# A change to a kernel

A Trainium2 kernel in raw Bass. Each change is traced through the code before it is run; then its result is given, and at the end why.

## The inputs

From the reference program:

~~~python
D_MODEL = 1024
BATCH = 1
SEQ = 1024
DEPTH = 1
N_MIXERS = 2
POOL_EXPAND = 2
D_POOL = POOL_EXPAND * D_MODEL
POOL_WINDOWS = (2, 4, 8, 16)
N_POOL_GROUPS = len(POOL_WINDOWS)
POOL_GROUP = D_POOL // N_POOL_GROUPS
HEAD_DIM = 64
N_HEADS = D_MODEL // HEAD_DIM
N_KV = 4
HPG = N_HEADS // N_KV
D_ATT = N_HEADS * HEAD_DIM
D_KV = N_KV * HEAD_DIM
N_BRANCH = 3
CMP_BLOCK = 32
CMP_STRIDE = 16
CMP_HIDDEN = 4 * HEAD_DIM
SEL_BLOCK = 64
SEL_TOPN = 8
WINDOW = 256
Q_BLOCK = 64
NSA_SPLITS = (D_ATT, D_KV, D_KV, D_KV, D_KV, D_KV, D_KV, D_ATT, N_BRANCH * N_HEADS)
NSA_VALUE_SLOTS = (2, 4, 6)
D_NSA_IN = sum(NSA_SPLITS)
N_POOL_LAYERS = (DEPTH + N_MIXERS - 1) // N_MIXERS
N_NSA_LAYERS = DEPTH // N_MIXERS
DN_ALPHA = (2.0 * DEPTH) ** 0.25
DN_BETA = (8.0 * DEPTH) ** -0.25
LN_EPS = 1e-5
NEG_INF = -1e30
FORCE_SCORE = 1e9
DEPTH_2 = 2
GRID_W = 64
CTX_LEN = 256
N_HEADS_2 = D_MODEL // HEAD_DIM
A_KV_HEADS = 4
A_GROUPS = N_HEADS_2 // A_KV_HEADS
A_WINDOW = 128
A_BLOCK = 128
def setup_inputs(seed=0):
    out = dict(first_inputs(seed))
    for name, value in second_inputs(seed + 1).items():
        if name != "x":
            out[name + "_2"] = value
    return out
def setup_inputs(seed=0):
    import zlib
    import numpy as np
    out = dict(_drawn_inputs(seed))
    spreads = {}
    factors = {'ln_b': 2.734,
     'pool_scale': 79.561,
     'b_ada_2': 8.0,
     'a_sink_2': 44.691,
     'b_rel_bias_2': 4.474,
     'ctx_2': 2.864}
    for name, (base, spread) in spreads.items():
        noise = np.random.default_rng([zlib.crc32(name.encode()), seed]).standard_normal(out[name].shape)
        drawn = base * np.exp(spread * noise) if base else spread * noise
        out[name] = __import__('jax').numpy.asarray(drawn.astype(out[name].dtype))
    for name, factor in factors.items():
        out[name] = (out[name] * factor).astype(out[name].dtype)
    return out
~~~

## The kernel

This version passes the check below. Parts that the changes do not touch are left out, as marked.

~~~python
from collections import namedtuple
from contextlib import ExitStack
import numpy as np
import concourse.bass as bass
from concourse import mybir
F32 = mybir.dt.float32
F32R = mybir.dt.float32r
ALU = mybir.AluOpType
ACT = mybir.ActivationFunctionType
P = 128
D = 1024
S = 1024
C = 256
TC = S + C
KT = D // P
HALF = 512
UNIT = KT * P
HD = 64
HEADS = 16
PAIRS = HEADS // 2
# ... lines 21 to 25 left out
NO_MAX = 3e38
SLOTS = 4
GROUPS = 4
WINDOWS = (2, 4, 8, 16)
PAD = 16
W_SLOTS = 3
L1_UNITS = 14
L1_CHUNKS = 8 * 2 + 2 * 4 + 4 * 4
ADA_UNITS = 48
# ... lines 35 to 37 left out
A_UNIT = GROUPS * L1_UNITS + 4
AO_UNIT = A_UNIT + 20
B_UNIT = AO_UNIT + OUT_UNITS[0]
BO_UNIT = B_UNIT + 4 * PAIRS
# ... lines 42 to 48 left out
LAT_CHUNKS = [(0, HALF), (HALF, HALF)]
ALL_CHUNKS = LAT_CHUNKS + [(S, C)]
MOD_ORDER = ((2, 0, 1), (0, 2, 1))
# ... lines 52 to 57 left out
GRID = 64
ROWS = S // GRID
KEY_COL = (0, 8, 24, 32)
COL_TYPE = (0, 1, 1, 2)
KEY_ROWS, KEY_COLS = 12, 32
LAT_KEYS = KEY_ROWS * KEY_COLS
KEYS = LAT_KEYS + C
KEY_TILES = KEYS // P
TAB_R, TAB_C = 23, 63
# ... lines 67 to 70 left out
TILES = (S // P + C // P, S // P)
TILE0 = (0, PAIRS * TILES[0])
# ... lines 73 to 75 left out
STAGED = PAIRS - 2
# ... lines 77 to 86 left out
def lay_out(layer, unit, index):
    turns = ([(0, 4), (4, 4), (8, 2)], [(0, 4), (4, 4), (8, 4), (12, 4), (16, 2)])[layer]
    stages = []
    for stage in PLANS[layer]:
        row = []
        for kind, pair in stage:
            if kind == "t":
                row += [Chunk(0, kind, pair, n, None, t0, tn, 0, tn) for n, (t0, tn) in enumerate(turns)]
            else:
                spans = LAT_CHUNKS if layer == 1 and kind in "qg" else ALL_CHUNKS
                row += [Chunk(0, kind, pair, n, unit, t0, tn, 0, KT) for n, (t0, tn) in enumerate(spans)]
# ... lines 98 to 113 stand in the diff
B_CHUNK = AO_CHUNK + len(AO_CHUNKS)
B_STAGES, BO_CHUNK = lay_out(1, B_UNIT, B_CHUNK)
# ... lines 116 to 121 stand in the diff
def residual_counts():
    place, count = {}, [0, 0]
    for groups in RES:
        for i, group in enumerate(groups):
            count[i % 2] += 16 * len(group)
            place.update((c.index, (i % 2, count[i % 2])) for c in group)
    return place
RES_PLACE = residual_counts()
CHUNKS = tuple({part: sorted((c for c in row if (c.kind, c.pair) == part), key=lambda c: c.n)
                for row, stage in zip(rows, plan) for part in stage} for rows, plan in zip(STAGES, PLANS))
# ... lines 132 to 148 left out
    for row in A_STAGES + B_STAGES + [AO_CHUNKS, BO_CHUNKS]:
# ... lines 150 to 153 left out
def in_parts(row, parts):
    cost = [(c, k, c.tn * 0.00134 if c.kind != "t" else 0.11) for c in row for k in range(c.steps)]
    total, past = sum(t for _, _, t in cost), 0.0
    cut = [[] for _ in range(parts)]
    for c, k, t in cost:
        part = cut[min(parts - 1, int((past + t / 2) / total * parts))]
        past += t
        if part and part[-1][0] is c:
            part[-1] = (c, part[-1][1], k + 1)
        else:
            part.append((c, k, k + 1))
    return cut
# ... lines 166 to 174 stand in the diff
    parts, last = PARTS[0][pair], TILES[0] - 1
    times = {}
    for n, part in enumerate(parts):
        for c in ended(part):
            if c.kind in "qk" and c.n == 1:
                times[c.kind, c.pair] = tuple(min(n + d, last) for d in (1, 3, 4))
    return times
def rope_count(n):
    return n + 1 if n < 2 else 2 * n
class Chain:
    def __init__(self, eng, sem):
        self.eng, self.sem, self.base = eng, sem, 0
    def __call__(self, ins):
        ins.then_inc(self.sem, 1)
        self.base += 1
        self.eng.wait_ge(self.sem, self.base)
def build(nc, a):
    ctx = ExitStack()
    sems = {}
    def sem(name):
        sems[name] = ctx.enter_context(nc.semaphore(name))
        return sems[name]
# ... lines 197 to 206 left out
        return nc.alloc_sbuf_tensor_at(name, shape, dt, offset=where)
    w_hi = sb("w_hi", [P, W_SLOTS, UNIT], F32R)
    w_lo_at = at[0]
    w_lo = sb("w_lo", [P, W_SLOTS, UNIT], F32R)
# ... lines 211 to 216 left out
    ada = sb("ada", [P, ADA_UNITS, 2])
# ... lines 218 to 252 left out
    u_hi = sb("u_hi", [P, KT, TC], F32R)
    u_lo_at = at[0]
    u_lo = sb("u_lo", [P, KT, TC], F32R)
# ... lines 256 to 260 left out
    g_row = sb("g_row", [P, D], offset=after_u + 40960)
    b_row = sb("b_row", [P, D], offset=after_u + 45056)
# ... lines 263 to 273 left out
    y_buf = (a_y, b_y)
    y_all = sb("y_all", [P, KT, TC], offset=u_lo_at)
# ... lines 276 to 298 left out
    early = (sb("early0", [P, 2, TC], offset=after_u), sb("early1", [P, 2, S], offset=bk0_at))
# ... lines 300 to 303 left out
    def bank(n, count=1):
        return psum[:, n * HALF:(n + count) * HALF]
# ... lines 306 to 308 left out
    ps_pt = [bank(4), bank(5)]
    ps_out = bank(3)[:, HALF - P:HALF]
    ps_rows = [bank(2 * n, 2) for n in range(ROW_SLOTS)]
    ps_back = bank(4, 2)
    c_silu = [bank(2 * who, 2) for who in range(2)]
    ada_products = bank(4, 2)
    residual = [nc.dram_tensor(f"residual{n}", [KT, P, TC if n == 0 else S], F32, kind="Internal").ap()
                for n in range(2)]
    staged = [nc.dram_tensor(f"staged{n}", [STAGED, P, TC if n == 0 else S], F32, kind="Internal").ap()
              for n in range(2)]
# ... lines 319 to 324 stand in the diff
    u_first = sem("u_first")
    x_hi_done, x_split, x_scaled, c_ready = sem("x_hi_done"), sem("x_split"), sem("x_scaled"), sem("c_ready")
    u_used, m_split, g_hi_done, g_split = sem("u_used"), sem("m_split"), sem("g_hi_done"), sem("g_split")
    ln_var, ln_rstd = sem("ln_var"), sem("ln_rstd")
    ln_turned, ln_scaled, ln_norm, ln_back, ln_stored = sem("ln_turned"), sem("ln_scaled"), sem("ln_norm"), sem("ln_back"), sem("ln_stored")
    par_ready = sem("par_ready")
    mod_done, mod_split = sem("mod_done"), sem("mod_split")
    res_ready, res_stored = sem("res_ready"), sem("res_stored")
    res_loaded = [sem("res_loaded0"), sem("res_loaded1")]
    early_loaded = sem("early_loaded")
    rope_loaded, mask_loaded, rows_loaded = sem("rope_loaded"), sem("mask_loaded"), sem("rows_loaded")
    rope_turned, rope_scaled = sem("rope_turned"), sem("rope_scaled")
    rope_added, rows_hi = sem("rope_added"), sem("rows_hi")
    q_split, k_split, b_hi_done = sem("q_split"), sem("k_split"), sem("b_hi_done")
    tab_loaded, bias_ready = sem("tab_loaded"), sem("bias_ready")
    score_done, logit_done, prob_done = sem("score_done"), sem("logit_done"), sem("prob_done")
    rec_done, prob_scaled = sem("rec_done"), sem("prob_scaled")
# ... lines 342 to 347 stand in the diff
    dve_step, pool_step = sem("dve_step"), sem("pool_step")
    block = ctx.enter_context(nc.Block())
    def start_at_one(eng, ready, value, signals):
        for s in signals:
            eng.wait_ge(ready, value).then_inc(s, 1)
    def after(eng, signal, count):
        return eng.wait_ge(signal, count + 1)
    def consumed(eng, c):
        after(eng, pj_free[c.index % 2], c.index // 2 + 1)
# ... lines 357 to 385 left out
        pair, t = divmod(g - TILE0[layer], TILES[layer])
# ... lines 387 to 392 left out
    def y_spans(layer):
        return ((ALL_CHUNKS[0], ALL_CHUNKS[2], ALL_CHUNKS[1]), LAT_CHUNKS)[layer]
    def mod_count(layer, ch):
        return len(MODS[0]) * layer + KT * (MOD_ORDER[layer].index(ch) + 1)
    def load_tab(sp, j, h):
        table = a["bias_tab"][bass.ds(2 * j + h, 1)]
        runs = bass.AP(tensor=table.tensor, offset=table.offset, ap=[[TAB_C, 8], [1, 16], [1, TAB_RUN]])
        sp.dma_start(tab[h][:, 0:TAB_RUN], runs).then_inc(tab_loaded, 16)
    @block.sync
    def _(sp):
# ... lines 403 to 408 stand in the diff
            after(sp, ada_done, n)
            sp.dma_start(w_ada[:, :], a["w_ada"][n]).then_inc(ada_loaded, 16)
        for k in range(KT):
            if k < W_SLOTS:
                load_unit(k)
            sp.dma_start(act_buf[:, k, 0:S], a["x_t"][:, k, :]).then_inc(x_loaded[k], 16)
        load_ada(0)
        for g in range(GROUPS):
            for u in range(L1_UNITS + (4 if g == GROUPS - 1 else 0)):
# ... lines 418 to 422 left out
                if g == GROUPS - 1 and u == 9:
                    sp.wait_ge(g_split, 8 * GROUPS)
                    sp.dma_start(act_buf[:, :, S:TC], a["ctx_t"]).then_inc(ctx_loaded, 16)
        for dst, src in ((rope_cos, "rope_cos"), (rope_sin, "rope_sin")):
            sp.dma_start(dst[:, :], a[src]).then_inc(rope_loaded, 16)
        load_unit(A_UNIT + 2)
        def store_residual(layer, n):
            t0, tn = ALL_CHUNKS[MOD_ORDER[layer][n]] if layer == 0 else LAT_CHUNKS[n]
            sp.wait_ge(res_ready, KT * (3 * layer + n + 1))
            sp.dma_start(residual[layer][:, :, t0:t0 + tn].rearrange("k p n -> p k n"), act_buf[:, :, t0:t0 + tn]).then_inc(res_stored, 16)
        def store_y(layer, pair):
# ... lines 434 to 444 stand in the diff
                sp.dma_start(early[layer][:, o, :], residual[layer][o]).then_inc(early_loaded, 16)
        def load_res(layer, i):
            for c in RES[layer][i]:
                sp.dma_start(res[:, i % 2, c.t0:c.t0 + c.tn], residual[layer][c.pair, :, c.t0:c.t0 + c.tn]).then_inc(
                    res_loaded[i % 2], 16)
        def store_out(i):
            sp.wait_ge(out_ready, i + 1)
            sp.dma_start(a["out"][i], out_tile[:, i % OUT_SLOTS, :]).then_inc(out_stored[i % OUT_SLOTS], 16)
        def store_last():
            i = S // P - 1
            for h in range(2):
                half = slice(h * HALF, (h + 1) * HALF)
                sp.wait_ge(last_ready, h + 1)
                sp.dma_start(a["out"][i, :, half], out_tile[:, i % OUT_SLOTS, half]).then_inc(out_stored[i % OUT_SLOTS], 16)
        def load_out(layer):
# ... lines 460 to 465 stand in the diff
                    load_unit(unit + W_SLOTS)
                if done >= 0 and done + 2 < len(RES[layer]):
                    for c in RES[layer][done]:
                        consumed(sp, c)
                    load_res(layer, done + 2)
                if layer == 1 and n >= KT + 2:
                    store_out(n - KT - 2)
        for n in range(3):
            store_residual(0, n)
        load_unit(A_UNIT + 3)
        sp.wait_ge(res_stored, 16 * 3)
        sp.dma_start(a_mask[:, :], a["a_mask"]).then_inc(mask_loaded, 16)
        for n in range(A_UNIT + 4, A_UNIT + 4 + 3):
# ... lines 479 to 490 stand in the diff
        store_residual(1, 0)
        load_unit(B_UNIT + W_SLOTS)
        store_residual(1, 1)
        for n in range(B_UNIT + 1, B_UNIT + 4):
            load_unit(n + W_SLOTS)
        for j in range(PAIRS - 1):
            n = B_UNIT + 4 * (j + 1) + W_SLOTS
            load_unit(n)
            load_unit(n + 1)
            sp.wait_ge(bias_ready, (j + 1) * (2 * B_BUILDS))
# ... lines 501 to 514 stand in the diff
        store_last()
        for s in range(OUT_SLOTS):
            sp.wait_ge(out_stored[s], 16 * (S // P // OUT_SLOTS + (s == OUT_SLOTS - 1)))
        sp.wait_ge(res_stored, 16 * 5)
        sp.wait_ge(y_stored, 16 * 2 * STAGED)
    @block.gpsimd
    def _(pool):
        step = Chain(pool, pool_step)
        def split(n):
            slot = n % W_SLOTS
            pool.wait_ge(w_loaded[slot], 16 * (n // W_SLOTS + 1))
            pool.tensor_copy(w_hi[:, slot, :], w_raw[:, slot, :]).then_inc(w_hi_done, 1)
            pool.wait_ge(w_hi_done, n + 1)
            pool.tensor_tensor(w_lo[:, slot, :], w_raw[:, slot, :], w_hi[:, slot, :].bitcast(F32),
                               ALU.subtract).then_inc(w_split, 1)
        def residuals(layer, ch):
            t0, tn = ALL_CHUNKS[ch]
            for k in range(KT):
                pool.wait_ge(mod_done, mod_count(layer, ch) - KT + k + 1)
                x = act_buf[:, k, t0:t0 + tn]
                if ch == 2:
                    ins = pool.tensor_scalar(x, x, ALPHA_2, None, ALU.mult)
                else:
                    ins = pool.tensor_scalar(x, x, par[:, 4 + 6 * layer, k:k + 1], par[:, 5 + 6 * layer, k:k + 1],
                                             ALU.mult, ALU.add)
                ins.then_inc(res_ready, 1)
# ... lines 541 to 557 left out
        split(A_UNIT + 1)
        root(0, 4)
        root(0, 5)
        split(A_UNIT + 2)
        root(0, 6)
        root(0, 7)
        def rope(kind, pair):
            n, raw = ROPES.index((kind, pair)), a_raw[kind, pair]
            pool.wait_ge(rope_turned, n + 1)
            pool.tensor_tensor(a_swap[:, :], a_swap[:, :], rope_sin[:, :], ALU.mult).then_inc(rope_scaled, 1)
# ... lines 568 to 582 stand in the diff
        pool.wait_ge(rope_loaded, 16 * 2)
        for j in range(PAIRS):
# ... lines 585 to 596 stand in the diff
        for n in range(AO_UNIT + W_SLOTS, AO_UNIT + KT + W_SLOTS):
            split(n)
        for i in range(6):
            root(1, i)
            split(AO_UNIT + KT + W_SLOTS + i)
        root(1, 6)
        root(1, 7)
        split(B_UNIT + 2)
# ... lines 605 to 607 left out
        def bias_tile(j, b):
            half, kind, slot = b // 3, b % 3, b % 2
# ... lines 610 to 612 left out
            for h in range(2):
                back, tile = LAST_BIAS_USE[b]
                pool.wait_ge(logit_done, (j - back) * B_STEPS + (STEP0[1] + 2 * tile + h + 1))
                src = tab[h][:, :].rearrange("p (r c) -> p r c", c=TAB_C)
                src = src[:, r0 - KEY_ROWS + 1:r0 + 1, c0 - KEY_COLS + 1:c0 + 1][:, ::-1, ::-1]
                dst = bias[:, h, slot, 0:LAT_KEYS].rearrange("p (r c) -> p r c", c=KEY_COLS)
# ... lines 619 to 621 left out
                pool.tensor_tensor(dst, dst, rm, ALU.add).then_inc(bias_ready, 1)
# ... lines 623 to 630 left out
        for j in range(PAIRS):
            n, more = B_UNIT + 4 * (j + 1), j + 1 < PAIRS
            bias_tile(j, 2)
            if more:
                split(n + W_SLOTS)
            if not more:
                split_y(1, 0, 1)
            bias_tile(j, 3)
            if not more:
                split_y(1, 2, 3, 4)
            bias_tile(j, 4)
            if more:
# ... lines 643 to 653 stand in the diff
            pool.tensor_tensor(out, out, b_row[:, :], ALU.add).then_inc(out_ready, 1)
        for n in range(BO_UNIT + W_SLOTS, BO_UNIT + KT + W_SLOTS):
            split(n)
        pool.wait_ge(rows_loaded, 16 * 2)
        root(2, 0)
        split(BO_UNIT + KT + W_SLOTS)
        root(2, 1)
        add_row(0)
        split(BO_UNIT + KT + W_SLOTS + 1)
# ... lines 663 to 666 left out
    def _(pe):
        def product(out, w, x, first, last):
            (wh, wl), (xh, xl) = w, x
            pe.matmul(out, wh, xh, start=first, stop=False)
            pe.matmul(out, wh, xl, start=False, stop=False)
            return pe.matmul(out, wl, xh, start=False, stop=last)
# ... lines 673 to 689 left out
        def dense(c, unit, w0, xs, kts, h, low=None):
            slot, out, t = unit % W_SLOTS, pj[c % 2], slice(h * HALF, (h + 1) * HALF)
            pe.wait_ge(w_split, unit + 1)
# ... lines 693 to 698 left out
            mm.then_inc(pj_done, 1)
        def as_loaded():
            order = [(n, k) for k0 in (0, 3) for n in range(2) for k in range(k0, k0 + 3)] + [(n, k) for k in (6, 7) for n in range(2)]
            for n, k in order:
# ... lines 703 to 705 left out
                for h in range(2):
# ... lines 707 to 709 left out
                    if k == KT - 1:
                        mm.then_inc(pj_done, 1)
        as_loaded()
        for g in range(GROUPS):
            unit = g * L1_UNITS
# ... lines 715 to 742 left out
        def work(layer, part):
            for c, lo, hi in part:
                out = pj[c.index % 2]
                if lo == 0:
                    after(pe, pj_free[c.index % 2], c.index // 2)
                    if c.unit is not None:
                        pe.wait_ge(w_split, c.unit + 1)
                if c.kind == "t":
                    rows = a_raw["v", c.pair] if layer == 0 else b_vt
                    if lo == 0:
                        for v in CHUNKS[layer]["v", c.pair]:
                            consumed(pe, v)
                    for t in range(c.t0 + lo, c.t0 + hi):
                        mm = pe.transpose(out[:, (t - c.t0) * P:(t - c.t0 + 1) * P], rows[:, t * P:(t + 1) * P], ident[:, :])
                else:
                    slot = c.unit % W_SLOTS
                    for n in range(lo, hi):
                        k = c.k0 + n
                        w = slice(k * P, (k + 1) * P)
                        mm = product(out[:, 0:c.tn], (w_hi[:, slot, w], w_lo[:, slot, w]),
                                     (u_hi[:, k, c.t0:c.t0 + c.tn], u_lo[:, k, c.t0:c.t0 + c.tn]), n == 0, n == c.steps - 1)
                if hi == c.steps:
                    mm.then_inc(pj_done, 1)
        def scores(layer, g):
# ... lines 767 to 776 left out
            if layer == 0:
                spans = [(c, n, lambda k, k0=k0, n=n: k[:, k0:k0 + n]) for c, k0, n in a_tile(t)[1]]
            else:
                spans = [(0, LAT_KEYS, lambda k: b_window(k[:, 0:S], t // 4, t % 4)), (LAT_KEYS, C, lambda k: k[:, S:TC])]
            for m, (q, k) in enumerate(((qh, kh), (qh, kl), (ql, kh))):
                for c, n, keys in spans:
                    for h in range(2):
                        r = slice(h * HD, (h + 1) * HD)
                        if m == 0 and h == 1 and c == KEYS - C and g >= 3:
                            pe.wait_ge(gated, g - 2)
# ... lines 787 to 813 left out
        def outputs(layer, g):
# ... lines 815 to 817 left out
            if g:
                pe.wait_ge(gated, g)
            pe.wait_ge(logit_done, min(s + 6, STEP0[layer] + 2 * PAIRS * TILES[layer]))
# ... lines 821 to 833 left out
        def project(layer, row, n, lo=0, hi=KT):
# ... lines 835 to 889 left out
            rest_of_start(1, 3)
        def attention(layer):
            first, end = TILE0[layer], TILE0[layer] + PAIRS * TILES[layer]
            for g in range(first, end):
                pair, t, _ = steps_of(layer, g)
                if g + 1 < end:
                    scores(layer, g + 1)
# ... lines 897 to 902 stand in the diff
                            pe.wait_ge(y_split_pool, len(below))
                        work(layer, [part])
                else:
                    work(layer, PARTS[layer][pair][t])
                if g > first:
                    outputs(layer, g - 1)
# ... lines 909 to 923 stand in the diff
            whole = [c for c in OUTS[layer] if c.kind == "o"]
            for i, c in enumerate(AGAIN[layer]):
                work(layer, [(c, 0, KT)])
                if i == 0:
                    for l in whole:
                        if l.pair == KT - 1 and l.n != 1:
                            consumed(pe, l)
# ... lines 931 to 948 left out
    def _(act):
# ... lines 950 to 953 left out
        for dst, src in loads:
            act.dma_start(dst, src).then_inc(const_loaded, 16)
        def wait_chunk(c):
            act.wait_ge(pj_done, c + 1)
# ... lines 958 to 965 left out
        for g in range(GROUPS):
            for i in range(4):
# ... lines 968 to 971 left out
                for h in range(2):
                    wait_chunk(l1_chunk(g, "u", i, h))
                    src, signal = (ps_first[h], u_first) if g == 0 and i == 1 else (pj[h], pj_free[h])
                    act.activation(u_pad[i % 2][:, PAD + h * HALF:PAD + (h + 1) * HALF], src, ACT.Copy).then_inc(signal, 1)
# ... lines 976 to 988 left out
        def modulate(layer, ch, *ks):
            t0, tn = ALL_CHUNKS[ch]
            q = 6 * layer + (2 if ch == 2 else 0)
            for k in ks:
# ... lines 993 to 998 left out
                act.activation(u_hi[:, k, t0:t0 + tn], x, ACT.Identity, scale=f, bias=o).then_inc(mod_done, 1)
# ... lines 1000 to 1013 left out
        def take(layer, c):
            span, src = slice(c.t0, c.t0 + c.tn), pj[c.index % 2][:, 0:c.tn]
            if c.kind in "tpo":
                return
            act.wait_ge(pj_done, c.index + 1)
            if c.kind == "g":
                y = y_buf[layer][c.pair % 2]
                if c.n == 0 and c.pair >= 2:
                    act.wait_ge(y_stored, 16 * (STAGED * layer + c.pair - 1))
                elif c.n == 0 and c.pair == 0:
                    act.wait_ge(res_stored, 16 * (3 + 2 * layer))
                act.activation(y[:, span], src, ACT.Tanh, scale=0.5).then_inc(gate_tanh, 1)
            elif layer == 0:
# ... lines 1027 to 1031 left out
                act.activation(raw[:, span], src, ACT.Copy, scale=Q_SCALE if c.kind == "q" else 1.0).then_inc(
                    pj_free[c.index % 2], 1)
            elif c.kind == "q":
                hi = bq[c.pair % 2][0]
                act.activation(hi[:, span].rearrange("p (b r c) -> p b r c", b=4, r=8),
                               src.rearrange("p (r b c) -> p b r c", b=4, r=8), ACT.Copy).then_inc(b_hi_done, 1)
            elif c.kind == "k":
                act.activation(bk[c.pair % 2][0][:, span], src, ACT.Copy, scale=Q_SCALE).then_inc(b_hi_done, 1)
            else:
                if c.n == 0 and c.pair == 1:
                    act.wait_ge(pj_done, CHUNKS[1]["t", 0][-1].index + 1)
                elif c.n == 0 and c.pair:
                    act.wait_ge(pt_done, STEP0[1] + 2 * ((c.pair - 2) * TILES[1] + V_TILE) + 18 // V_TURNS)
                if c.n < 2:
                    for cb in range(4):
                        dst = b_vt[:, cb * HALF + c.n * C:cb * HALF + (c.n + 1) * C].rearrange("p (r c) -> p r c", c=KEY_COLS)
                        ins = act.activation(dst, src.rearrange("p (r c) -> p r c", c=GRID)[
                            :, :, KEY_COL[cb]:KEY_COL[cb] + KEY_COLS], ACT.Copy)
                else:
                    ins = act.activation(b_vt[:, 16 * P:18 * P], src, ACT.Copy)
                ins.then_inc(pj_free[c.index % 2], 1)
# ... lines 1053 to 1125 left out
        def attention(layer):
            first, end = TILE0[layer], TILE0[layer] + PAIRS * TILES[layer]
            for g in range(first, end):
                pair, t, _ = steps_of(layer, g)
                more = g + 1 < end
# ... lines 1131 to 1179 left out
    def _(dve):
# ... lines 1181 to 1189 left out
        def window(g, i):
# ... lines 1191 to 1197 left out
            src, lo, sh = u, 0, 1
            for n in range(g + 1):
                dst = win[n % 2]
                lo += sh
                step(dve.tensor_tensor(dst[:, lo:PAD + S], src[:, lo:PAD + S], src[:, lo - sh:PAD + S - sh], ALU.add))
                src, sh = dst, 2 * sh
# ... lines 1204 to 1211 left out
        def modulation(n):
            dve.wait_ge(ada_loaded, 16 * (n + 1))
            dve.wait_ge(c_ready, 2)
            for who in range(2):
                ins = dve.tensor_tensor_reduce(ada_products, w_ada[:, :], c_silu[who], 1.0, b_ada[:, n:n + 1], ALU.mult, ALU.add,
# ... lines 1217 to 1290 left out
        def scales(n):
            s = n % ROW_SLOTS
            dve.wait_ge(ln_rstd, n + 1)
            dve.tensor_scalar(neg_mean[:, s:s + 1], mean_var[:, s, 0:1], rstd[:, s:s + 1], -1.0, ALU.mult,
                              ALU.mult).then_inc(ln_scaled, 1)
        def normalise(ln, i):
# ... lines 1297 to 1302 left out
            dve.tensor_scalar(by_halves(x_hat[:, n % 2, :]), from_halves(ps_rows[s]), mean_var[:, s, 0:1], rstd[:, s:s + 1], ALU.subtract,
                              ALU.mult).then_inc(ln_norm, 1)
        def low_part(layer, ch, *ks):
            t0, tn = ALL_CHUNKS[ch]
            for k in ks:
                n = mod_count(layer, ch) - KT + k
                dve.wait_ge(mod_done, n + 1)
                dve.tensor_tensor(u_lo[:, k, t0:t0 + tn], u_tmp[:, n % MOD_SLOTS, 0:tn], u_hi[:, k, t0:t0 + tn].bitcast(F32),
                                  ALU.subtract).then_inc(mod_split, 1)
        def normalise_last(i):
            n, place = LN0[2] + i, i % 2
            if i == 0:
                dve.wait_ge(rows_loaded, 16 * 2)
# ... lines 1316 to 1319 left out
            if i < S // P - 1:
                dve.tensor_tensor(out, x_hat[:, place, :], g_row[:, :], ALU.mult).then_inc(out_scaled, 1)
                return
            for h in range(2):
                half = slice(h * HALF, (h + 1) * HALF)
                step(dve.tensor_tensor(out[:, half], x_hat[:, place, half], g_row[:, half], ALU.mult))
                dve.tensor_tensor(out[:, half], out[:, half], b_row[:, half], ALU.add).then_inc(last_ready, 1)
# ... lines 1327 to 1336 left out
        def add_rope(kind, pair):
            raw = a_raw[kind, pair]
            dve.wait_ge(rope_scaled, rope_count(ROPES.index((kind, pair))))
            ins = dve.tensor_tensor(raw[:, 0:S], raw[:, 0:S], a_swap[:, :], ALU.add)
            if (kind, pair) in ROPES[:2]:
                ins.then_inc(rope_added, 1)
                dve.wait_ge(rope_added, ROPES.index((kind, pair)) + 1)
            else:
                step(ins)
        def low_rows(kind):
            raw, (hi, lo) = a_raw[kind, 0], (aq if kind == "q" else ak)[0]
            dve.wait_ge(rows_hi, "kq".index(kind) + 1)
            dve.tensor_tensor(lo[:, :], raw[:, :], hi[:, :].bitcast(F32), ALU.subtract).then_inc(
                q_split if kind == "q" else k_split, 1)
        def split_rows(kind, pair):
# ... lines 1352 to 1355 left out
            dve.tensor_tensor(lo[:, :], raw[:, :], hi[:, :].bitcast(F32), ALU.subtract).then_inc(
# ... lines 1357 to 1365 left out
        def take(layer, c):
            span, src, free = slice(c.t0, c.t0 + c.tn), pj[c.index % 2][:, 0:c.tn], pj_free[c.index % 2]
            if c.kind == "p":
                residual_sum(layer, c)
            elif c.kind == "t":
                dve.wait_ge(pj_done, c.index + 1)
# ... lines 1372 to 1374 left out
            elif c.kind == "g":
                dve.wait_ge(gate_tanh, GATE_COUNT[c.index])
                y = y_buf[layer][c.pair % 2][:, span]
                dve.scalar_tensor_tensor(y, y, 1.0, src, ALU.add, ALU.mult).then_inc(free, 1)
            elif layer == 1 and c.kind == "q":
                dve.wait_ge(b_hi_done, HI_COUNT[c.index])
                hi, lo = (x[:, span].rearrange("p (b r c) -> p b r c", b=4, r=8) for x in bq[c.pair % 2])
                dve.tensor_tensor(lo, src.rearrange("p (r b c) -> p b r c", b=4, r=8), hi.bitcast(F32),
                                  ALU.subtract).then_inc(free, 1)
            elif layer == 1 and c.kind == "k":
                dve.wait_ge(b_hi_done, HI_COUNT[c.index])
                hi, lo = (x[:, span] for x in bk[c.pair % 2])
                dve.scalar_tensor_tensor(lo, src, Q_SCALE, hi.bitcast(F32), ALU.mult, ALU.subtract).then_inc(free, 1)
        def logit(layer, g, h):
# ... lines 1389 to 1393 left out
            if layer == 0:
                start, m0 = sink_neg[:, 2 * pair + h:2 * pair + h + 1], a_tile(t)[3]
                add = a_mask[:, m0:m0 + KEYS - c0]
                if t < 2:
                    step(dve.tensor_copy(logits[n][:, KEYS + 1:KEYS + 2], start))
            else:
                b = 3 * (t // 4) + COL_TYPE[t % 4]
                start, add = NO_MAX, bias[:, h, b % 2, :]
                dve.wait_ge(bias_ready, pair * (2 * B_BUILDS) + (2 * b + h + 1))
            dve.wait_ge(score_done, s + 1)
            dve.tensor_tensor_reduce(logits[n][:, c0 + 1:KEYS + 1], ps_score[h][:, P + c0:P + KEYS], add, -1.0,
                                     start, ALU.add, ALU.min, neg_max[:, n:n + 1]).then_inc(logit_done, 1)
# ... lines 1406 to 1419 left out
                    "p (t d) -> p t d", d=HD))
            dve.tensor_copy(prob_t[:, g % 2, h, 0:n, HD:P], ps_pt[1][:, 0:n * HD].rearrange("p (t q) -> p t q", q=HD)).then_inc(pt_dve, 1)
        def gate_output(layer, g):
            pair, t, _ = steps_of(layer, g)
            consumed(dve, CHUNKS[layer]["g", pair][t // 4])
            dve.wait_ge(pv_done, g + 1)
            out, y = ps_out, y_tile(layer, y_buf[layer][pair % 2], t)
            if layer == 1:
# ... lines 1428 to 1437 stand in the diff
            for c in row[n:]:
                if c is last_gate:
                    dve.wait_ge(res_stored, 16 * (3 + 2 * layer))
                    if layer == 0:
                        dve.wait_ge(mask_loaded, 16)
                    for h in range(2):
                        logit(layer, TILE0[layer], h)
                    for h in range(2):
                        invert(TILE0[layer], h)
# ... lines 1447 to 1476 left out
        def attention(layer):
            first, end = TILE0[layer], TILE0[layer] + PAIRS * TILES[layer]
            for g in range(first, end):
                pair, t, _ = steps_of(layer, g)
                more = g + 1 < end
                if g > first:
                    take_probs(layer, g - 1, 1)
                if more:
                    logit(layer, g + 1, 0)
                take_probs(layer, g, 0)
                if more:
                    logit(layer, g + 1, 1)
                    invert(g + 1, 0)
                    invert(g + 1, 1)
                if pair == PAIRS - 1:
# ... lines 1492 to 1497 stand in the diff
                    take(layer, c)
                if g > first:
                    gate_output(layer, g - 1)
            take_probs(layer, end - 1, 1)
            gate_output(layer, end - 1)
            for n in range(len(y_spans(layer))):
                low_y(layer, KT - 1, n)
        def residual_sum(layer, c):
            o, span = c.pair, slice(c.t0, c.t0 + c.tn)
            add = out = early[layer][:, o % 2, span]
            if c.kind == "p":
                dve.wait_ge(early_loaded, 32 * (layer + 1))
            else:
                out = act_buf[:, o, span]
            if c.kind == "o":
# ... lines 1513 to 1524 stand in the diff
                    normalise(1, i - 1)
                if layer == 1 and i >= 2:
                    normalise_last(i - 2)
                if layer == 1 and i:
                    statistics(LN0[2] + i - 1)
                if layer == 0 and i == 5:
                    low_part(1, 0, 0, 1)
                residual_sum(layer, c)
# ... lines 1533 to 1568 left out
def weight_units(w_in, w_grp, w_out, a_in, a_out, b_in, b_out):
    units, span = [], np.arange(P)
    width = GROUPS * HALF
# ... lines 1572 to 1576 left out
    pairs = np.concatenate([pair_heads(jj) for jj in range(PAIRS)])
    for kind, n in (part for stage in A_PLAN for part in stage):
# ... lines 1579 to 1585 left out
    for kind, j in (part for stage in B_PLAN for part in stage):
# ... lines 1587 to 1598 left out
def shape_tables():
# ... lines 1600 to 1605 left out
    for half in range(2):
        first = np.clip(8 * half + rr - 4, 0, ROWS - 8)[:, None]
        key = 4 * half + np.arange(KEY_ROWS)
        row_mask[:, half] = np.where((key >= first) & (key < first + 8), 0, MASKED)
    col_mask = np.zeros((P, 3, KEY_COLS))
    for kind, cb in enumerate((0, 1, 3)):
        first = np.clip(cb * 16 + qq - 8, 0, GRID - 16)[:, None]
        key = KEY_COL[cb] + np.arange(KEY_COLS)
# ... lines 1614 to 1616 left out
    before, behind = (np.where(seen, 0, MASKED) for seen in (col[None] >= p[:, None], col[None] <= p[:, None]))
# ... lines 1618 to 1653 left out
~~~

## The check

Each version is built for the chip and then run in the instruction-level simulator with its race detector on. The run must end, and the outputs must be finite and agree with the reference within bounds. A version can fail by a data race, a semaphore race, a deadlock, NaN or inf, wrong values, a read of memory that it has not written, or a refusal by the build. The simulator fills memory that was never written with NaN and refuses most reads of bytes that still belong to an earlier tile.

## Change 1, to the kernel above

~~~diff
--- before.py
+++ after.py
@@ -98,16 +98,20 @@
                 unit += 1
         if not stages:
             row.sort(key=lambda c: STARTS[layer].index((c.kind, c.n)))
+        row.sort(key=lambda c: (c.kind, c.pair, c.n) == ("g", PAIRS - 1, 1))
         stages.append([c._replace(index=index + n) for n, c in enumerate(row)])
         index += len(row)
     return stages, index
 def out_chunks(layer, unit, index):
     early, first = ((0, 2), (0, 1))[layer], ((0, 2), (0,))[layer]
-    row = [("p", o, n, o, 0, KT - 1) for o in range(2) for n in early] + [("o", 2, n, 2, 0, KT) for n in first]
-    row += [("r", o, n, o, KT - 1, 1) for o in range(2) for n in early] + [("o", 2, 1, 2, 0, KT)]
+    order = [(o, n) for o in range(2) for n in early] if layer == 0 else [(o, n) for n in early for o in range(2)]
+    row = [("p", o, n, o, 0, KT - 1) for o, n in order] + [("o", 2, n, 2, 0, KT) for n in first]
+    row += [("o", 2, 1, 2, 0, KT)]
     row += [("o", o, n, o, 0, KT) for o in range(3, KT) for n in first]
     row += [("o", o, 1, KT + i, 0, KT) for i, o in enumerate(OUT_AGAIN[layer])]
     return [Chunk(index + i, kind, o, n, unit + u, *ALL_CHUNKS[n], k0, steps) for i, (kind, o, n, u, k0, steps) in enumerate(row)]
+def last_steps(layer):
+    return [c._replace(index=4 * layer + i, kind="r", k0=KT - 1, steps=1) for i, c in enumerate(sorted(EARLY[layer], key=lambda c: c.pair))]
 A_CHUNK = GROUPS * L1_CHUNKS
 A_STAGES, AO_CHUNK = lay_out(0, A_UNIT, A_CHUNK)
 AO_CHUNKS = out_chunks(0, AO_UNIT, AO_CHUNK)
@@ -116,6 +120,8 @@
 BO_CHUNKS = out_chunks(1, BO_UNIT, BO_CHUNK)
 STAGES, OUTS = (A_STAGES, B_STAGES), (AO_CHUNKS, BO_CHUNKS)
 EARLY = tuple([c for c in row if c.kind == "p"] for row in OUTS)
+LAST = tuple(last_steps(layer) for layer in range(2))
+LAST_END = {c.unit: c.index + 1 for row in LAST for c in row}
 AGAIN = tuple(row[-len(again):] for row, again in zip(OUTS, OUT_AGAIN))
 RES = tuple([[c for c in row if c.kind == "o" and c.unit == u] for u in sorted({c.unit for c in row if c.kind == "o"})]
             for row in OUTS)
@@ -166,9 +172,15 @@
 def early_parts(layer):
     a0, a1, b0, b1 = EARLY[layer]
     third = OUTS[layer][4]
-    parts = [[], [], [], [(a0, 0, 3), (a1, 0, 3)], [(a0, 3, 5), (a1, 3, 5)], [(a0, 5, 7), (a1, 5, 7)]]
-    return parts + ([[(b0, 0, 5)], [(b0, 5, 7), (b1, 0, 7)], [(third, 0, 4)], [(third, 4, 7)]], [[(b0, 0, 7)], [(b1, 0, 7)]])[layer]
-PARTS = tuple([in_parts(row, TILES[layer]) for row in STAGES[layer][1:]] + [early_parts(layer)] for layer in range(2))
+    late = STAGES[layer][-1][-1]
+    parts = [[(late, 0, 3)], [(late, 3, 6)], [(late, 6, 8)]]
+    parts += [[(a0, 0, 3), (a1, 0, 3)], [(a0, 3, 5), (a1, 3, 5)], [(a0, 5, 7), (a1, 5, 7)]]
+    return parts + ([[(b0, 0, 5)], [(b0, 5, 7), (b1, 0, 7)], [(third, 0, 4)], [(third, 4, 7)]],
+                    [[(b0, 0, 4)], [(b0, 4, 7), (b1, 0, 7)]])[layer]
+PARTS = tuple([in_parts(row, TILES[layer]) for row in STAGES[layer][1:-1]] + [in_parts(STAGES[layer][-1][:-1], TILES[layer])]
+              + [early_parts(layer)] for layer in range(2))
+Y_FIRST = (((0, HALF), (S, C)), ((0, HALF),))
+Y_LOADS = (16 * len(Y_FIRST[0]), 16 * (len(Y_FIRST[0]) + len(Y_FIRST[1])))
 def ended(part):
     return [c for c, _, hi in part if hi == c.steps]
 def rope_times(pair):
@@ -319,6 +331,7 @@
     w_loaded = [sem(f"w_loaded{n}") for n in range(W_SLOTS)]
     w_hi_done, w_split = sem("w_hi_done"), sem("w_split")
     ada_loaded, ada_done = sem("ada_loaded"), sem("ada_done")
+    last_done = sem("last_done")
     pj_done, pj_free = sem("pj_done"), [sem("pj_free0"), sem("pj_free1")]
     const_loaded, ctx_loaded = sem("const_loaded"), sem("ctx_loaded")
     x_loaded = [sem(f"x_loaded{k}") for k in range(KT)]
@@ -342,6 +355,7 @@
     pt_done, pt_act, pt_dve = sem("pt_done"), sem("pt_act"), sem("pt_dve")
     pv_done, gate_tanh, gated = sem("pv_done"), sem("gate_tanh"), sem("gated")
     y_stored, y_loaded = sem("y_stored"), [sem(f"y_loaded{k}") for k in range(STAGED)]
+    y_more, y_late_hi, y_late = [sem(f"y_more{k}") for k in range(STAGED)], sem("y_late_hi"), sem("y_late")
     y_hi_done, y_split, y_split_pool = sem("y_hi_done"), sem("y_split"), sem("y_split_pool")
     out_scaled, out_ready, last_ready = sem("out_scaled"), sem("out_ready"), sem("last_ready")
     out_stored = [sem(f"out_stored{s}") for s in range(OUT_SLOTS)]
@@ -403,6 +417,8 @@
         def load_unit(n):
             if n >= W_SLOTS:
                 sp.wait_ge(pj_done, UNIT_END[n - W_SLOTS])
+            if n - W_SLOTS in LAST_END:
+                sp.wait_ge(last_done, LAST_END[n - W_SLOTS])
             slot = n % W_SLOTS
             sp.dma_start(w_raw[:, slot, :], a["weights"][UNIT_SRC[n]]).then_inc(w_loaded[slot], 16)
         def load_ada(n):
@@ -434,11 +450,12 @@
             sp.wait_ge(gated, TILE0[layer] + (pair + 1) * TILES[layer])
             buf = y_buf[layer][pair % 2]
             sp.dma_start(staged[layer][pair], buf[:, :]).then_inc(y_stored, 16)
-        def load_y(layer):
-            sp.wait_ge(pj_done, (AO_CHUNK, BO_CHUNK)[layer])
+        def load_y(layer, loaded, spans, chunks):
+            sp.wait_ge(pj_done, chunks)
             sp.wait_ge(y_stored, 16 * STAGED * (layer + 1))
             for k in range(STAGED):
-                sp.dma_start(y_all[:, k, 0:(TC, S)[layer]], staged[layer][k]).then_inc(y_loaded[k], 16)
+                for t0, tn in spans:
+                    sp.dma_start(y_all[:, k, t0:t0 + tn], staged[layer][k, :, t0:t0 + tn]).then_inc(loaded[k], 16)
         def load_early(layer):
             sp.wait_ge(logit_done, STEP0[layer] + 2 * (PAIRS - 1) * TILES[layer])
             for o in range(2):
@@ -460,6 +477,10 @@
             sp.wait_ge(logit_done, STEP0[layer] + 2 * PAIRS * TILES[layer])
             for n in range(2):
                 load_res(layer, n)
+            if layer == 1:
+                sp.wait_ge(gated, TILE0[1] + PAIRS * TILES[1])
+                for dst, src in ((g_row, "ln_g3"), (b_row, "ln_b3")):
+                    sp.dma_start(dst[:, :], bass.AP(tensor=a[src].tensor, offset=0, ap=[[0, P], [1, D]])).then_inc(rows_loaded, 16)
             for n in range(OUT_UNITS[layer]):
                 unit, done = (AO_UNIT, BO_UNIT)[layer] + n, n - 2
                 if unit + W_SLOTS < ALL_UNITS:
@@ -479,12 +500,14 @@
             load_unit(n)
         for j in range(PAIRS - 1):
             for kind, pair in A_PLAN[j + 1]:
-                if kind != "t":
+                if kind != "t" and (kind, pair) != ("g", PAIRS - 1):
                     load_unit(CHUNKS[0][kind, pair][0].unit + W_SLOTS)
             if j < STAGED:
                 store_y(0, j)
-        load_y(0)
+        load_y(0, y_loaded, Y_FIRST[0], AO_CHUNK - 1)
         load_early(0)
+        load_unit(AO_UNIT + 2)
+        load_y(0, y_more, LAT_CHUNKS[1:], AO_CHUNK)
         for h in range(2):
             load_tab(sp, 0, h)
         load_out(0)
@@ -501,14 +524,13 @@
             for h in range(2):
                 load_tab(sp, j + 1, h)
             load_unit(n + 2)
-            load_unit(n + 3)
             if j < STAGED:
+                load_unit(n + 3)
                 store_y(1, j)
-        load_y(1)
+        load_y(1, y_loaded, Y_FIRST[1], BO_CHUNK - 1)
         load_early(1)
-        sp.wait_ge(gated, TILE0[1] + PAIRS * TILES[1])
-        for dst, src in ((g_row, "ln_g3"), (b_row, "ln_b3")):
-            sp.dma_start(dst[:, :], bass.AP(tensor=a[src].tensor, offset=0, ap=[[0, P], [1, D]])).then_inc(rows_loaded, 16)
+        load_unit(BO_UNIT + 2)
+        load_y(1, y_more, LAT_CHUNKS[1:], BO_CHUNK)
         load_out(1)
         for i in range(3, S // P - 1):
             store_out(i)
@@ -568,15 +590,24 @@
             if pair:
                 pool.tensor_tensor(raw[:, 0:S], raw[:, 0:S], rope_cos[:, :], ALU.mult).then_inc(rope_scaled, 1)
         def split_y(layer, *pairs):
-            width = (TC, S)[layer]
             for k in pairs:
                 if k < STAGED:
-                    pool.wait_ge(y_loaded[k], 16 * (layer + 1))
-                    y = y_all[:, k, 0:width]
+                    pool.wait_ge(y_loaded[k], Y_LOADS[layer])
                 else:
                     pool.wait_ge(gated, TILE0[layer] + (k + 1) * TILES[layer])
-                    y = y_buf[layer][k % 2][:, :]
-                pool.tensor_copy(u_hi[:, k, 0:width], y).then_inc(y_hi_done, 1)
+                    pool.wait_ge(pj_done, (AO_CHUNK, BO_CHUNK)[layer] - 1)
+                src = y_all[:, k, :] if k < STAGED else y_buf[layer][k % 2]
+                for t0, tn in Y_FIRST[layer]:
+                    ins = pool.tensor_copy(u_hi[:, k, t0:t0 + tn], src[:, t0:t0 + tn])
+                ins.then_inc(y_hi_done, 1)
+        def split_late(layer, *pairs):
+            for k in pairs:
+                if k < STAGED:
+                    pool.wait_ge(y_more[k], 16 * (layer + 1))
+                else:
+                    pool.wait_ge(pj_done, (AO_CHUNK, BO_CHUNK)[layer])
+                src = y_all[:, k, HALF:S] if k < STAGED else y_buf[layer][k % 2][:, HALF:S]
+                pool.tensor_copy(u_hi[:, k, HALF:S], src).then_inc(y_late_hi, 1)
         pool.wait_ge(par_ready, 2)
         for ch in MOD_ORDER[0]:
             residuals(0, ch)
@@ -585,12 +616,17 @@
             for kind, pair in A_PLAN[j]:
                 if kind in "qk":
                     rope(kind, pair)
-                if kind != "t":
+                if kind != "t" and (kind, pair) != ("g", PAIRS - 1):
                     split(CHUNKS[0][kind, pair][0].unit + W_SLOTS)
         split_y(0, *range(PAIRS - 1))
         for k in POOL_LOW[0]:
             pool.wait_ge(y_hi_done, k + 1)
-            pool.tensor_tensor(u_lo[:, k, :], y_all[:, k, :], u_hi[:, k, :].bitcast(F32), ALU.subtract).then_inc(y_split_pool, 1)
+            for t0, tn in Y_FIRST[0]:
+                ins = pool.tensor_tensor(u_lo[:, k, t0:t0 + tn], y_all[:, k, t0:t0 + tn], u_hi[:, k, t0:t0 + tn].bitcast(F32),
+                                         ALU.subtract)
+            ins.then_inc(y_split_pool, 1)
+        split(AO_UNIT + 2)
+        split_late(0, *range(KT - 1))
         pool.wait_ge(gated, TILE0[1])
         pool.memset(bias[:, :, :, LAT_KEYS:KEYS], 0.0).then_inc(pool_step, 1)
         step.base += 1
@@ -643,11 +679,16 @@
                 split(n + 1 + W_SLOTS)
             else:
                 split_y(1, 5, 6)
+                split_late(1, 0, 1, 2, 3)
             bias_tile(j, 5)
+            if not more:
+                split_late(1, 4, 5, 6)
+                split(BO_UNIT + 2)
             if more:
                 split(n + 2 + W_SLOTS)
                 first_bias(j + 1)
-                split(n + 3 + W_SLOTS)
+                if j + 2 < PAIRS:
+                    split(n + 3 + W_SLOTS)
         def add_row(t):
             pool.wait_ge(out_scaled, t + 1)
             out = out_tile[:, t % OUT_SLOTS, :]
@@ -897,6 +938,13 @@
                 turn_probs(layer, g, 0)
                 if pair == PAIRS - 1:
                     for part in PARTS[layer][pair][t]:
+                        if part[0].kind == "g":
+                            work(layer, [part])
+                            continue
+                        if part[0].n == 1:
+                            pe.wait_ge(y_late, (KT - 1) * layer + part[2])
+                            work(layer, [part])
+                            continue
                         below = [k for k in POOL_LOW[layer] if k < part[2]]
                         pe.wait_ge(y_split, LOW_COUNT[0] * layer + part[2] - len(below))
                         if below:
@@ -909,15 +957,27 @@
                 turn_probs(layer, g, 1)
             outputs(layer, end - 1)
         def last_pair_there(layer, c):
+            if c.t0 == HALF:
+                pe.wait_ge(y_late, (KT - 1) * (layer + 1))
             pe.wait_ge(y_split, LOW_COUNT[0] * layer + KT - len(POOL_LOW[layer]) + [t0 for t0, _ in y_spans(layer)].index(c.t0))
+        def last_step(layer, c):
+            last_pair_there(layer, c)
+            consumed(pe, next(e for e in EARLY[layer] if (e.pair, e.n) == (c.pair, c.n)))
+            slot, w = c.unit % W_SLOTS, slice(c.k0 * P, (c.k0 + 1) * P)
+            product(bank(c.index % 4)[:, 0:c.tn], (w_hi[:, slot, w], w_lo[:, slot, w]),
+                    (u_hi[:, c.k0, c.t0:c.t0 + c.tn], u_lo[:, c.k0, c.t0:c.t0 + c.tn]), True, True).then_inc(last_done, 1)
         def output_projection(layer):
             n = len(EARLY[layer])
             third = OUTS[layer][n:n + (2, 1)[layer]]
             for c in third[1 - layer:]:
                 work(layer, [(c, 0, KT - 1)])
+            for c in LAST[layer][:2]:
+                last_step(layer, c)
             for c in third:
                 last_pair_there(layer, c)
                 work(layer, [(c, KT - 1, KT)])
+            for c in LAST[layer][2:]:
+                last_step(layer, c)
             for c in OUTS[layer][n + len(third):-len(AGAIN[layer])]:
                 last_pair_there(layer, c)
                 work(layer, [(c, 0, c.steps)])
@@ -1428,10 +1488,15 @@
                 out = out.rearrange("p (r c) -> p r c", c=16)
             dve.scalar_tensor_tensor(y, out, 0.5, y, ALU.mult, ALU.mult).then_inc(gated, 1)
         def low_y(layer, k, n=0):
-            t0, tn = y_spans(layer)[n] if k == KT - 1 else (0, (TC, S)[layer])
             dve.wait_ge(y_hi_done, (KT - 1 + len(ALL_CHUNKS)) * layer + k + n + 1)
-            src = y_all[:, k, t0:t0 + tn] if k < STAGED else y_buf[layer][k % 2][:, t0:t0 + tn]
-            dve.tensor_tensor(u_lo[:, k, t0:t0 + tn], src, u_hi[:, k, t0:t0 + tn].bitcast(F32), ALU.subtract).then_inc(y_split, 1)
+            src = y_all[:, k, :] if k < STAGED else y_buf[layer][k % 2]
+            for t0, tn in Y_FIRST[layer] if k < KT - 1 else y_spans(layer)[n:n + 1]:
+                ins = dve.tensor_tensor(u_lo[:, k, t0:t0 + tn], src[:, t0:t0 + tn], u_hi[:, k, t0:t0 + tn].bitcast(F32), ALU.subtract)
+            ins.then_inc(y_split, 1)
+        def low_late(layer, k):
+            dve.wait_ge(y_late_hi, (KT - 1) * layer + k + 1)
+            src = y_all[:, k, HALF:S] if k < STAGED else y_buf[layer][k % 2][:, HALF:S]
+            dve.tensor_tensor(u_lo[:, k, HALF:S], src, u_hi[:, k, HALF:S].bitcast(F32), ALU.subtract).then_inc(y_late, 1)
         def rest_of_start(layer, n):
             row = STAGES[layer][0]
             last_gate = [c for c in row if c.kind == "g"][-1]
@@ -1492,6 +1557,9 @@
                     lows = ({1: (0,), 2: (2,), 3: (4,), 4: (6,)}, {1: (0,), 2: (1, 2), 3: (3, 4), 4: (5, 6)})[layer]
                     for k in lows.get(t, ()):
                         low_y(layer, k)
+                    late = ({5: (0,), 6: (1, 2), 7: (3, 4), 8: (5, 6)}, {5: (0, 1, 2, 3), 6: (4, 5, 6)})[layer]
+                    for k in late.get(t, ()):
+                        low_late(layer, k)
                 if layer == 0:
                     rope_due(pair, t)
                 for c in ended(PARTS[layer][pair][t]):
@@ -1513,12 +1581,20 @@
                 place, count = RES_PLACE[c.index]
                 dve.wait_ge(res_loaded[place], count)
                 add = res[:, place, span]
+            g = ada[:, 24 * layer + 16 + o, c.n // 2:c.n // 2 + 1]
+            if c.kind == "r":
+                dve.wait_ge(last_done, c.index + 1)
+                dve.scalar_tensor_tensor(out, bank(c.index % 4)[:, 0:c.tn], g, add, ALU.mult, ALU.add)
+                return
             dve.wait_ge(pj_done, c.index + 1)
-            g = ada[:, 24 * layer + 16 + o, c.n // 2:c.n // 2 + 1]
             dve.scalar_tensor_tensor(out, pj[c.index % 2][:, 0:c.tn], g, add, ALU.mult, ALU.add).then_inc(pj_free[c.index % 2], 1)
         def output_sums(layer):
             dve.wait_ge(y_split, sum(LOW_COUNT[:layer + 1]))
-            for c in OUTS[layer][len(EARLY[layer]):-len(AGAIN[layer])]:
+            n = len(EARLY[layer])
+            third = OUTS[layer][n:n + (2, 1)[layer]]
+            for c in LAST[layer][:2] + third + LAST[layer][2:]:
+                residual_sum(layer, c)
+            for c in OUTS[layer][n + len(third):-len(AGAIN[layer])]:
                 residual_sum(layer, c)
             for i, c in enumerate(AGAIN[layer]):
                 if layer == 0 and i:
~~~

### Trace

1. Hunks in order.
 - `lay_out`: sorts chunk ("g", 7, 1) to the end of its stage.
 - `out_chunks`: reorders layer 1's "p" chunks and drops the "r" chunks. `last_steps` rebuilds those with indices 0..7.
 - `LAST`, `LAST_END`: new tables.
 - `early_parts`, `PARTS`, `Y_FIRST`, `Y_LOADS`: the late gate runs in the last pair's parts 0..2.
 - Semaphores: `last_done`, six `y_more`, `y_late_hi`, `y_late`.
 - SP: `load_unit` gains a wait, `load_y` goes in two spans, units AO_UNIT+2 and BO_UNIT+2 load later, and the g_row/b_row loads move into `load_out`.
 - Pool: `split_y` narrows, `split_late` is new, splits move.
 - PE: late gate, `y_late` waits, `last_step` into PSUM banks 0..3.
 - DVE: `low_y` narrows, `low_late` is new, "r" sums read `bank(c.index % 4)`.

2. Indices. The late gate gets AO_CHUNK-1 (or BO_CHUNK-1), and PE runs it at t=0,1,2 as steps 0-3, 3-6, 6-8, before a0 (AO_CHUNK) at t=3. So `pj_done` still rises in index order. Layer 0 has 6+4 parts for 10 tiles, layer 1 6+2 for 8. DVE takes a part's ended chunks in the same tile, so the late gate is taken at t=2. ACT's attention loop is left out, but its `take` returns on `c.kind in "tpo"`, which shows it is called on the early "p" chunks and so on the last pair's parts. The gate's n=1 half is first needed by tile 4, through `gate_output(g - 1)` at t=5. Closed. a1 needs index AO_CHUNK-1 consumed, and DVE consumes it at t=2.

3. Does the y load overwrite `u_lo` while the late gate reads it? `y_all` sits at `u_lo_at`. The late gate reads columns HALF..S. The first load waits `pj_done` ≥ AO_CHUNK-1 and writes only (0,HALF) and (S,C); layer 1 writes only (0,HALF). The second load waits `pj_done` ≥ AO_CHUNK, that is, the late gate done. `u_hi` follows the same rule: k<6 through `y_loaded` or `y_more`, k=6 through explicit `pj_done` waits. The u_lo writers follow `y_hi_done` or `y_late_hi`. The spans are disjoint; closed.

4. Load counts. Layer 0 puts 2×16 on each `y_loaded[k]`, layer 1 a further 16: `Y_LOADS` = (32, 48). Each wait is for the full total; the Trainium skill's DMA page warns that a smaller count can pass early when two transfers share a semaphore. `y_more` gives 16 per layer, awaited as 16 and 32.

5. Can `y_hi_done` be met by the wrong increments? Pool adds seven; the k=7 spans follow in lines left out. A k=7 span needs its tiles gated, the first being tile 3 at DVE t=4, and there `low_y` of k=6, which waits for all seven, comes before `gate_output`. The order stands in both layers.

6. Late counts. Layer 0: `low_late` at t=5..8 takes 0; 1,2; 3,4; 5,6. Layer 1: 0..3 at t=5, 4..6 at t=6. Seven each. PE's layer 1 b0 at t=6 waits `y_late` ≥ 7+4, supplied by DVE t=5; at t=7, b0 and b1 wait 14, supplied at t=6. The DVE t=5 iteration needs only scores of tile 6, which PE issues at its t=5. No cycle.

7. Can Pool's order deadlock in layer 1? Last pair: bias 2, y 0-1, bias 3, y 2-4, bias 4, y 5-6, late 0-3, bias 5, late 4-6, unit BO_UNIT+2. The late copies need the late gate (PE t=2) and SP's second load, which is behind `load_early` (pair 6's logits) and `load_unit(BO_UNIT + 2)` (late gate done). Bias 5 is needed by tile 7's logit at DVE t=6; its slot (1) was last used by b=3, tile 4, whose logit runs at DVE t=3. `low_late` 4..6 comes after that logit in DVE order. It closes without a cycle.

8. Weight units. The gate unit of pair 7 is taken as AO_UNIT-1; A_PLAN is left out, but BO's arithmetic agrees: j=6 gives n+3 = B_UNIT+28+3+3 = BO_UNIT+2, exactly the one skipped. Pool skips the same one (`j + 2 < PAIRS`) and splits it later, still in unit order, which `w_hi_done` ≥ n+1 needs. Layer 0 goes AO+1, AO+2, then AO+3. Layer 0 uses AO+2 at t=8, after SP has loaded it past t=2. Units AO+0 and AO+1 are reloaded only after `last_done` 2 and 4 (6 and 8 in layer 1), so the last step's weights survive.

9. Redistribution of stage parts. Without the late gate, pair 6's layer 0 stage (taken as q, then gate spans 0 and 2) costs 21.95 against 27.4. q's n=1 then ends at (10.98-0.34)/21.95×10, part 4, giving rope times 5, 7, 8, still ahead of tile 0's logit at t=9. q's third span ends in part 6, before 8. In layer 1 the q, k and v steps end by 28544/32768×8 = 6.97, part 6, before PE's scores at t=7. The constant V_TILE is left out, so the value transposes' exact tile cannot be rechecked.

10. PSUM of `last_step`. Banks 0..3 hold scores, and bank 3's last 128 columns are `ps_out`. The Trainium skill's PSUM page makes an unordered PE write against a DVE read of one bank a collision. `last_pair_there` waits for a k=7 `y_split`. DVE issues those `low_y` after the final `gate_output`, so all logits and the last `ps_out` read are over. For layer 0 the spans (0, S) map to y_spans indices 0 and 1; both come after it. Each bank is written once per layer: indices 0..3 and 4..7 modulo 4. `product(..., True, True)` has `start` only on its first matmul, so three products accumulate.

11. What protects banks 0..3 afterwards? `ps_rows` shares them. "r" sums carry no increment, but DVE runs `LAST[:2] + third + LAST[2:]` before the whole chunks, and PE does `consumed(pe, l)` on pair-7 chunks in the AGAIN loop. The VectorE queue is strict FIFO per the skill, so the reads are over. PE's and DVE's orders in the projection match, so `last_done` and `pj_done` waits do not cross.

12. Data of the "r" sum: `add` is `early`, written by the "p" sum. PE waits `consumed` of that "p" chunk, then `last_done` reaches DVE, which orders the read. `act_buf` is written only after `y_split` is complete. The late readers of `y_buf` are covered too: DVE's come before the last `y_split` increments in its own stream, and DVE waits for those, and Pool's copies were awaited through `y_late_hi`. Closed.

13. PE reads of HALF in the projection: `last_pair_there` waits `y_late` ≥ 7(layer+1) and the k=7 span. The AGAIN chunks (n=1) follow ("o", 2, 1), which waited; all eight k are covered.

14. Row loads. g_row/b_row still wait for all `gated`. Layer 1's first `load_res`, however, now comes ahead of that wait, guarded by `logit_done` alone. Does `res` alias something read after the last logit? Its placement is left out. Layer 0 already loads it under the same kind of wait, which does not settle layer 1's overlays. This stays the residual risk.

15. Operands: Pool's new copies touch SBUF only; DVE's "r" has one PSUM tensor plus a per-partition scalar. Nine more semaphores are a small growth.

16. Weighing: no fault follows from the printed lines. The riskiest new access is `last_step` writing banks 0..3, closed by the k=7 `y_split` wait behind the final `gate_output`. Unseen are the `res` placement and V_TILE. The forecast is a pass.

Verdict before the run: it passes the check (chance of passing: 80 in 100).

### Result

The version passed the check. It also gave the right result on a Trainium2 chip.

## Why change 1 passed

A near version failed with a semaphore race:

~~~text
SemaphoreRace: SP (I-448) increments semaphore 170:y_loaded1 from 32 to 48 and is not ordered after Pool (I-1154)'s wait for it >= 32, which can be met by SP (I-430) (incremented it to 16), SP (I-431) (incremented it to 32) and also by SP (I-431) (incremented it to 32) and this update: on hardware the wait may pass after either.
~~~

From that version to this one (the hunks that bear on the fault; 3 others are left out):

~~~diff
--- before.py
+++ after.py
@@ -180,5 +181,5 @@
               + [early_parts(layer)] for layer in range(2))
 Y_FIRST = (((0, HALF), (S, C)), ((0, HALF),))
-Y_LOADS = (0, 16 * (len(Y_FIRST[0]) + 1))
+Y_LOADS = (16 * len(Y_FIRST[0]), 16 * (len(Y_FIRST[0]) + len(Y_FIRST[1])))
 def ended(part):
     return [c for c, _, hi in part if hi == c.steps]
@@ -355,5 +356,5 @@
     pv_done, gate_tanh, gated = sem("pv_done"), sem("gate_tanh"), sem("gated")
     y_stored, y_loaded = sem("y_stored"), [sem(f"y_loaded{k}") for k in range(STAGED)]
-    y_late_hi, y_late = sem("y_late_hi"), sem("y_late")
+    y_more, y_late_hi, y_late = [sem(f"y_more{k}") for k in range(STAGED)], sem("y_late_hi"), sem("y_late")
     y_hi_done, y_split, y_split_pool = sem("y_hi_done"), sem("y_split"), sem("y_split_pool")
     out_scaled, out_ready, last_ready = sem("out_scaled"), sem("out_ready"), sem("last_ready")
@@ -450,10 +451,10 @@
             buf = y_buf[layer][pair % 2]
             sp.dma_start(staged[layer][pair], buf[:, :]).then_inc(y_stored, 16)
-        def load_y(layer, spans, chunks):
+        def load_y(layer, loaded, spans, chunks):
             sp.wait_ge(pj_done, chunks)
             sp.wait_ge(y_stored, 16 * STAGED * (layer + 1))
             for k in range(STAGED):
                 for t0, tn in spans:
-                    sp.dma_start(y_all[:, k, t0:t0 + tn], staged[layer][k, :, t0:t0 + tn]).then_inc(y_loaded[k], 16)
+                    sp.dma_start(y_all[:, k, t0:t0 + tn], staged[layer][k, :, t0:t0 + tn]).then_inc(loaded[k], 16)
         def load_early(layer):
             sp.wait_ge(logit_done, STEP0[layer] + 2 * (PAIRS - 1) * TILES[layer])
@@ -504,8 +505,8 @@
             if j < STAGED:
                 store_y(0, j)
-        load_y(0, Y_FIRST[0], AO_CHUNK - 1)
+        load_y(0, y_loaded, Y_FIRST[0], AO_CHUNK - 1)
         load_early(0)
         load_unit(AO_UNIT + 2)
-        load_y(0, LAT_CHUNKS[1:], AO_CHUNK)
+        load_y(0, y_more, LAT_CHUNKS[1:], AO_CHUNK)
         for h in range(2):
             load_tab(sp, 0, h)
@@ -527,8 +528,8 @@
                 load_unit(n + 3)
                 store_y(1, j)
-        load_y(1, Y_FIRST[1], BO_CHUNK - 1)
+        load_y(1, y_loaded, Y_FIRST[1], BO_CHUNK - 1)
         load_early(1)
         load_unit(BO_UNIT + 2)
-        load_y(1, LAT_CHUNKS[1:], BO_CHUNK)
+        load_y(1, y_more, LAT_CHUNKS[1:], BO_CHUNK)
         load_out(1)
         for i in range(3, S // P - 1):
@@ -592,5 +593,5 @@
             for k in pairs:
                 if k < STAGED:
-                    pool.wait_ge(y_loaded[k], Y_LOADS[layer] + 16 * len(Y_FIRST[layer]))
+                    pool.wait_ge(y_loaded[k], Y_LOADS[layer])
                 else:
                     pool.wait_ge(gated, TILE0[layer] + (k + 1) * TILES[layer])
@@ -603,5 +604,5 @@
             for k in pairs:
                 if k < STAGED:
-                    pool.wait_ge(y_loaded[k], Y_LOADS[layer] + 16 * (len(Y_FIRST[layer]) + 1))
+                    pool.wait_ge(y_more[k], 16 * (layer + 1))
                 else:
                     pool.wait_ge(pj_done, (AO_CHUNK, BO_CHUNK)[layer])
~~~

The easiest place to break was the completion count for the y loads. Layer 0 now fetches each staged pair in two goes: first the `Y_FIRST` spans (0, HALF) and (S, C), later (HALF, HALF). Pool starts `split_y` when the first two have landed, and its wait is `pool.wait_ge(y_loaded[k], Y_LOADS[layer])`, that is 32.

In the near version the late DMA raised the same `y_loaded[k]`. The message shows it: I-430 and I-431 bring `y_loaded1` to 16 and 32, and I-448, the third load on this semaphore and so layer 0's late one, brings it from 32 to 48. SP waited for `pj_done` at AO_CHUNK before that load. The late gate chunk that completes this count does not need Pool's `split_y` wait for k = 1, so nothing ordered the increment of `y_loaded1` after that wait, nor after the two increments that the wait counts. The DMA page gives the rule: each engine posts its own +1, so a later DMA's early increments can fill the count before an earlier DMA has landed.

Here the late load goes to its own semaphore, through `load_y(0, y_more, LAT_CHUNKS[1:], AO_CHUNK)`, and `split_late` waits on `y_more[k]`. `y_loaded[k]` next rises for layer 1, after `pj_done` reaches BO_CHUNK - 1. That needs weight splits which Pool issues after its layer 0 waits. `y_more` is ordered across layers the same way.

The trace in hindsight. Step 6's "needs only scores of tile 6" is too narrow: at t=5 DVE also runs `take_probs(layer, g, 0)`, which needs PE's `turn_probs(layer, g, 0)`; PE issues that in its own t=5 before its `work`, so there is still no cycle. Step 4 bears on the deciding place: it counted 32 and 48 on `y_loaded` and 16 and 32 on `y_more`, and cited the shared-semaphore rule. It did not show that layer 1's increments come after layer 0's Pool waits; the splits Pool issues in between supply that.

Step 9 rests on the left-out PLANS and V_TILE. Step 14 rests on the left-out placement of `res`. Step 5 leaves the pair-7 copies, and step 2 ACT's loop, to unseen lines. The simulator pass settles, for this schedule, that these gave no race, deadlock or wrong value there. On the chip only the right result of the run is known.

To carry over. When one load is split into an early and a late DMA and a consumer starts after the early part, check that the late DMA's increments cannot reach the semaphore of that wait, or are ordered after that wait or after the increments it counts, in every layer that reuses the semaphore.
